# A change to a kernel

A Trainium2 kernel in Tile. Each change is traced through the code before it is run; then its result is given, and at the end why.

## The inputs

From the reference program:

~~~python
D_MODEL = 2048
BATCH = 1
SEQ = 256
DEPTH = 1
A_HEADS = 8
A_HEAD_DIM = 128
A_WIDTH = A_HEADS * A_HEAD_DIM
MOBA_BLOCK = 256
MOBA_TOPK = 3
MOBA_QBLOCK = 64
R_HEADS = 4
R_QK_DIM = 256
R_V_DIM = 512
R_QK_WIDTH = R_HEADS * R_QK_DIM
R_V_WIDTH = R_HEADS * R_V_DIM
R_CHUNK = 256
_FF_RAW = -(-8 * D_MODEL // 3)
D_FF = -(-_FF_RAW // 256) * 256
EPS = 1e-6
SEQ_ALIGN = 256
GLA_HEADS = 4
GLA_DK = 128
GLA_DV = 256
GLA_RANK = 16
GLA_TAU = 16.0
GLA_CHUNK = 64
DIFF_HEADS = 4
DIFF_DQK = 128
DIFF_DV = 2 * DIFF_DQK
Q_BLOCK = 128
D_FF_2 = 5632
CONV_W = 3
GLA_QK = GLA_HEADS * GLA_DK
GLA_V = GLA_HEADS * GLA_DV
DIFF_QK = DIFF_HEADS * 2 * DIFF_DQK
DIFF_V = DIFF_HEADS * DIFF_DV
MIX_WIDTH = GLA_V + DIFF_V
IN_SPLITS = (GLA_QK, GLA_QK, GLA_V, GLA_V, GLA_RANK, DIFF_QK, DIFF_QK, DIFF_V)
IN_COLS = sum(IN_SPLITS)
_drawn_inputs = setup_inputs
def setup_inputs(seed=0):
    out = dict(first_inputs(seed))
    for name, value in second_inputs(seed + 1).items():
        if name != "x":
            out[name + "_2"] = value
    return out
def setup_inputs(seed=0):
    import zlib
    import numpy as np
    out = dict(_drawn_inputs(seed))
    spreads = {}
    factors = {'q_norm': 8.0, 'k_norm': 8.0, 'b_alpha_2': 3.052, 'lambda_q1_2': 8.0, 'conv_b_2': 5.383}
    for name, (base, spread) in spreads.items():
        noise = np.random.default_rng([zlib.crc32(name.encode()), seed]).standard_normal(out[name].shape)
        drawn = base * np.exp(spread * noise) if base else spread * noise
        out[name] = __import__('jax').numpy.asarray(drawn.astype(out[name].dtype))
    for name, factor in factors.items():
        out[name] = (out[name] * factor).astype(out[name].dtype)
    return out
~~~

## The kernel

This version passes the check below.

~~~python
import math
from collections import deque
from contextlib import ExitStack
import numpy as np
import concourse.bass as bass
import concourse.tile as tile
from concourse import bacc, mybir
from concourse.bass_utils import run_bass_kernel_spmd
F32 = mybir.dt.float32
F32R = mybir.dt.float32r
AF = mybir.ActivationFunctionType
ALU = mybir.AluOpType
AX = mybir.AxisListType
P = 128
S = 256
D = 2048
KT = D // P
EPS = 1e-6
FF = 5632
NHF = FF // P // 2
A_HEADS = 8
R_HEADS = 4
G_HEADS = 4
D_HEADS = 4
LEVELS = (1, 2, 4, 8, 16, 32, 64)
NEG = -1.0e30
SC128 = 128 ** -0.5
SLOTS = 15
LEAD_DMA = 5
LEAD_SPLIT = 2
RAW_BUFS = 4
PART_BUFS = 4
ACC_BUFS = 4
class Sched:
    def __init__(self, nc, wpool, blocks):
        self.nc, self.wp, self.blocks = nc, wpool, blocks
        self.n_dma = self.n_split = self.pos = 0
        self.raw, self.parts = {}, {}
        self.now = 0
        self.timed = deque()
        self.work = (deque(), deque())
        self.pre, self.post = [], []
        self.ended = deque()
    def later(self, n, fn):
        self.timed.append((self.now + n, fn))
    @staticmethod
    def cuts(block, n):
        return [slice(0, n)] if block else [slice(0, n // 2), slice(n // 2, n)]
    def load(self, upto):
        while self.n_dma <= min(upto, len(self.blocks) - 1):
            src = self.blocks[self.n_dma]
            n = src.shape[1]
            raw = self.wp.tile([P, 1024], F32, name="wraw", tag="wraw", bufs=RAW_BUFS)
            for c in self.cuts(self.n_dma, n):
                self.nc.sync.dma_start(raw[:, c], src[:, c])
                if self.n_dma == 0:
                    self.between()
            self.raw[self.n_dma] = raw
            self.n_dma += 1
    def split(self, upto):
        nc = self.nc
        while self.n_split <= min(upto, len(self.blocks) - 1):
            n = self.blocks[self.n_split].shape[1]
            raw = self.raw.pop(self.n_split)
            hi = self.wp.tile([P, 1024], F32R, name="whi", tag="whi", bufs=PART_BUFS)
            lo = self.wp.tile([P, 1024], F32R, name="wlo", tag="wlo", bufs=PART_BUFS)
            for c in self.cuts(self.n_split, n):
                nc.scalar.activation(hi[:, c], raw[:, c], AF.Copy)
                nc.vector.tensor_tensor(lo[:, c], raw[:, c], hi[:, c].bitcast(F32), op=ALU.subtract)
                if self.n_split == 0:
                    self.between()
            self.parts[self.n_split] = (hi, lo)
            self.n_split += 1
    def advance(self, g):
        where = next(g, None)
        if where == "pre":
            self.pre.append(g)
        elif where == "post":
            self.post.append(g)
    def take(self, n=1):
        pre, self.pre = self.pre, []
        for g in pre:
            self.advance(g)
        last = self.pos + n - 1
        self.load(last + LEAD_DMA)
        self.split(self.pos + LEAD_SPLIT)
        post, self.post = self.post, []
        for g in post:
            self.advance(g)
        got = [self.parts.pop(self.pos + i) for i in range(n)]
        self.pos += n
        return got
    def end(self, cond, fn, *args):
        self.ended.append((cond, fn, args))
    def drain(self, most=0):
        while self.ended:
            cond, fn, args = self.ended[0]
            if not cond():
                if len(self.ended) <= most:
                    return
                if not self.step():
                    assert self.timed
                    self.run_timed()
                continue
            self.ended.popleft()
            g = fn(*args)
            if g is not None:
                self.advance(g)
    def run_timed(self):
        self.now += 1
        due = [f for n, f in self.timed if n <= self.now]
        self.timed = deque((n, f) for n, f in self.timed if n > self.now)
        for f in due:
            f()
    def tick(self):
        self.run_timed()
        self.step()
    def step(self):
        some = False
        for w in self.work:
            while w:
                try:
                    next(w[0])
                    some = True
                    break
                except StopIteration:
                    w.popleft()
        return some
    def flush(self):
        self.drain()
        while self.timed or self.pre or self.post:
            for g in [*self.pre, *self.post]:
                (self.pre if g in self.pre else self.post).remove(g)
                self.advance(g)
            self.run_timed()
def body(ctx, tc, A, outT):
    nc = tc.nc
    cst = ctx.enter_context(tc.tile_pool(name="cst", bufs=1))
    big = ctx.enter_context(tc.tile_pool(name="big", bufs=SLOTS))
    wpool = ctx.enter_context(tc.tile_pool(name="wpool", bufs=1))
    tmp = ctx.enter_context(tc.tile_pool(name="tmp", bufs=1))
    ps = ctx.enter_context(tc.tile_pool(name="ps", bufs=1, space=bass.MemoryType.PSUM))
    ctx.enter_context(tc.manual_schedule())
    def slot(shape, dt=F32, name="slot"):
        return big.tile(shape, dt, name=name, tag="T8", bufs=SLOTS)
    def t256(name):
        return tmp.tile([P, S], F32, name=name, tag="u", bufs=9)
    def t384(name):
        return tmp.tile([P, 384], F32, name=name, tag="v", bufs=5)
    def t512(name):
        return tmp.tile([P, 512], F32, name=name, tag="w", bufs=3)
    def small(n, name, bufs=2):
        return tmp.tile([P, n], F32, name=name, tag=name, bufs=bufs)
    def mtile():
        return ps.tile([P, 512], F32, name="m", tag="m", bufs=3)
    def const(name, queue=nc.gpsimd):
        src = A[name]
        t = cst.tile(list(src.shape), F32, name="c_" + name, tag="c_" + name)
        queue.dma_start(t, src)
        return t
    def copy(out, in_, scale=None):
        if scale is None:
            nc.scalar.activation(out, in_, AF.Copy)
        else:
            nc.scalar.activation(out, in_, AF.Identity, scale=scale)
    def tt(out, a, b, op):
        nc.vector.tensor_tensor(out, a, b, op=op)
    def stt(out, a, s, b, op0, op1):
        nc.vector.scalar_tensor_tensor(out, a, s, b, op0=op0, op1=op1)
    def halves(dst, src, scale=None):
        copy(dst[:, 0], src, scale)
        hi = dst[:, 0].bitcast(F32)
        if scale is None:
            tt(dst[:, 1], src, hi, ALU.subtract)
        else:
            stt(dst[:, 1], src, scale, hi, ALU.mult, ALU.subtract)
    def total(out, acc):
        t = tmp.tile([P, S], F32, name="t", tag="t", bufs=3)
        copy(t, acc[:, S:])
        tt(out, acc[:, :S], t, ALU.add)
    xin = [slot([P, 8, S], name="xin") for _ in range(2)]
    g_mix = const("norm_mix", nc.scalar)
    ident = const("ident")
    relm = const("relm")
    gains = {n: const(n) for n in ("norm_ffn", "attn_pre_norm_2", "attn_post_norm_2",
                                   "ffn_pre_norm_2", "ffn_post_norm_2", "gla_norm_2", "diff_norm_2",
                                   "qk_norm", "lams", "conv_w_2", "conv_b_2")}
    ones = cst.tile([P, P], F32, name="ones")
    nc.vector.memset(ones, 1.0)
    warm = cst.tile([P, 1], F32, name="warm")
    nc.scalar.activation(warm, ones[:, 0:1], AF.Square)
    neghalf = cst.tile([P, 32], F32, name="neghalf")
    nc.vector.memset(neghalf, -0.5)
    arow = [cst.tile([P, S + 2], F32, name=f"arow{i}", tag=f"arow{i}") for i in range(2)]
    for a in arow:
        nc.vector.memset(a[:, :2], 0.0)
    tasks = []
    def yes():
        return True
    def T(arr, f, nk, rhs, evac, when=yes, order=None):
        ks = order or [list(range(k, min(k + 8, nk))) for k in range(0, nk, 8)]
        tasks.append(("T", [arr[f, :, c[0] * P:(c[-1] + 1) * P] for c in ks], ks, rhs, [evac], when))
    def pair(arr, fs, nk, rhs, evacs, when=yes):
        ks = [list(range(k, min(k + 8, nk))) for k in range(0, nk, 8)]
        tasks.append(("T", [arr[f, :, c[0] * P:(c[-1] + 1) * P] for c in ks for f in fs], ks, rhs, evacs, when))
    def V(arr, g, lhs, evac):
        tasks.append(("V", [arr[g, c].rearrange("p a b -> p (a b)") for c in range(KT // 2)], None, lhs, evac, yes))
    def C(fn):
        tasks.append(("C", [], None, None, fn, yes))
    st = {}
    class Norm:
        def __init__(self, name, n, dim):
            self.name, self.n, self.dim, self.i = name, n, dim, 0
            self.ready = False
        def feed(self, src):
            if self.i == 0:
                self.acc = tmp.tile([P, S], F32, name="nacc", tag="nacc", bufs=1)
                nc.scalar.activation(self.acc, src, AF.Square)
            else:
                sq = tmp.tile([P, S], F32, name="sq", tag="sq", bufs=3)
                nc.scalar.activation(sq, src, AF.Square)
            self.i += 1
            last = self.i == self.n
            if self.i > 1:
                yield "pre"
                tt(self.acc, self.acc, sq, ALU.add)
            if last:
                q.later(1, lambda: self.close(self.acc))
        def close(self, total, wait=2):
            m = mtile()
            for k in range(2):
                nc.tensor.matmul(m[:, k:k + 1], total[:, k * P:(k + 1) * P], ones[:, 0:1], start=True, stop=True)
            ms = small(2, "ms")
            nc.vector.tensor_scalar(ms, m[:, :2], 1.0 / self.dim, EPS, op0=ALU.mult, op1=ALU.add)
            self.r = cst.tile([P, 2], F32, name="r_" + self.name)
            nc.gpsimd.tensor_tensor(self.r, ms, neghalf[:, :2], op=ALU.pow)
            q.later(wait, self.spread)
        def spread(self):
            m = bcast(self.r)
            self.bc_ps = m[:, :S]
            self.bc = tmp.tile([P, S], F32, name="rbc", tag="rbc", bufs=2)
            copy(self.bc, m[:, :S])
            self.ready = True
    nx, n1, n2, nm, n3, nf = [Norm(n, KT, D) for n in ("x", "x1", "x2", "m", "x3", "f")]
    def row_rstd(sqs, dim, out2):
        m = mtile()
        for i, sq in enumerate(sqs):
            for k in range(2):
                nc.tensor.matmul(m[:, k:k + 1], sq[:, k * P:(k + 1) * P], ones[:, 0:1],
                                 start=(i == 0 and k == 0), stop=(i == len(sqs) - 1), skip_group_check=True)
        ms = small(2, "ms")
        nc.vector.tensor_scalar(ms, m[:, :2], 1.0 / dim, EPS, op0=ALU.mult, op1=ALU.add)
        nc.gpsimd.tensor_tensor(out2, ms, neghalf[:, :2], op=ALU.pow)
    def bcast(col2):
        m = mtile()
        for k in range(2):
            nc.tensor.transpose(m[:, k * P:(k + 1) * P], col2[:, k:k + 1].to_broadcast([P, P]), ident)
        return m
    def new_hx(key):
        st[key] = [None] * 4
    def hx_part(key, f):
        if st[key][f // 4] is None:
            st[key][f // 4] = slot([P, 4, 2, S], F32R, name=key)
        return st[key][f // 4][:, f % 4]
    def rhs_of(key):
        return lambda k: st[key][k // 4][:, k % 4]
    hx1 = rhs_of("hx1")
    def alloc(key, shape, n=None, dt=F32):
        def fn():
            st[key] = slot(shape, dt, name=key) if n is None else [slot(shape, dt, name=key) for _ in range(n)]
        C(fn)
    st["qks"] = None
    def qk_evac(key, f, base):
        def evac(acc):
            y = st[key][:, f]
            total(y, acc)
            yield "post"
            sq = tmp.tile([P, S], F32, name="sq", tag="sq", bufs=3)
            nc.scalar.activation(sq, y, AF.Square)
            def stats():
                if st["qks"] is None:
                    st["qks"] = mtile()
                for k in range(2):
                    c = base + 2 * f + k
                    nc.tensor.matmul(st["qks"][:, c:c + 1], sq[:, k * P:(k + 1) * P], ones[:, 0:1],
                                     start=True, stop=True)
            q.later(1, stats)
        return evac
    def raw_evac(key, f):
        return lambda acc: total(st[key][:, f], acc)
    alloc("qa", [P, 8, S])
    alloc("ka", [P, 8, S])
    for f in range(8):
        T(A["w_qa"], f, KT, hx1, qk_evac("qa", f, 0))
    for f in range(8):
        T(A["w_ka"], f, KT, hx1, qk_evac("ka", f, 16))
    def attention():
        yield
        yield
        r = nx.r
        r2 = small(2, "r2")
        tt(r2, r, r, ALU.mult)
        f32t = small(32, "qkf", 1)
        ms = small(32, "qkm", 1)
        tt(ms.rearrange("p (a b) -> p a b", b=2), st["qks"][:, :32].rearrange("p (a b) -> p a b", b=2),
           r2[:, None, :].to_broadcast([P, 16, 2]), ALU.mult)
        nc.vector.tensor_scalar(ms, ms, 1.0 / 128, EPS, op0=ALU.mult, op1=ALU.add)
        nc.gpsimd.tensor_tensor(f32t, ms, neghalf, op=ALU.pow)
        gqk = small(1, "gqk", 1)
        stt(gqk, gains["qk_norm"][:, 0:1], SC128, gains["qk_norm"][:, 1:2], ALU.mult, ALU.mult)
        yield
        yield
        tt(f32t.rearrange("p (a b) -> p a b", b=2), f32t.rearrange("p (a b) -> p a b", b=2),
           r[:, None, :].to_broadcast([P, 16, 2]), ALU.mult)
        yield
        st["oa"] = [slot([P, 4, 2, S], F32R, name="oa") for _ in range(2)]
        for h in range(A_HEADS):
            m = bcast(f32t[:, 16 + 2 * h:18 + 2 * h])
            kh = t256("kh")
            stt(kh, st["ka"][:, h], gqk, m[:, :S], ALU.mult, ALU.mult)
            yield
            pexp = yield from softmax_rows(st["qa"][:, h], kh, f32t[:, 2 * h:2 * h + 2], -(2.0 ** -(h + 1)))
            p, rs = pexp
            nc.vector.tensor_scalar(p[:, :P], p[:, :P], rs[:, 0:1], None, op0=ALU.mult)
            nc.vector.tensor_scalar(p[:, P:], p[:, P:], rs[:, 1:2], None, op0=ALU.mult)
            yield
            pt = transpose_rows(p)
            while ("va", h // 4) not in st:
                yield
            yield
            m = mtile()
            va = st["va"]
            nc.tensor.matmul(m[:, :S], va[:, 0, h * P:(h + 1) * P], pt[:, :S], start=True, stop=False)
            nc.tensor.matmul(m[:, P:S], va[:, 1, h * P:(h + 1) * P], pt[:, S:], start=False, stop=True)
            halves(st["oa"][h // 4][:, h % 4], m[:, :S])
            yield
    def softmax_rows(qT, kT, fq, slope, scale2=None):
        m = mtile()
        nc.tensor.matmul(m[:, :P], qT[:, :P], kT[:, :P], start=True, stop=True)
        nc.tensor.matmul(m[:, P:384], qT[:, P:], kT, start=True, stop=True)
        s = t384("s")
        copy(s[:, :P], m[:, :P], fq[:, 0:1])
        copy(s[:, P:], m[:, P:384], fq[:, 1:2])
        stt(s, relm, slope, s, ALU.mult, ALU.add)
        nmx = small(2, "nmx")
        nc.vector.tensor_reduce(nmx[:, 0:1], s[:, :P], axis=AX.X, op=ALU.max, negate=True)
        nc.vector.tensor_reduce(nmx[:, 1:2], s[:, P:], axis=AX.X, op=ALU.max, negate=True)
        yield
        sums = small(2, "sums", 4)
        nc.scalar.activation(s[:, :P], s[:, :P], AF.Exp, bias=nmx[:, 0:1], accum_out=sums[:, 0:1])
        nc.scalar.activation(s[:, P:], s[:, P:], AF.Exp, bias=nmx[:, 1:2], accum_out=sums[:, 1:2])
        rs = small(2, "rs", 4)
        nc.vector.reciprocal(rs, sums)
        return s, rs
    def transpose_rows(p):
        m = mtile()
        nc.tensor.transpose(m[:, :P], p[:, :P], ident)
        nc.tensor.transpose(m[:, P:S], p[:, P:S], ident)
        nc.tensor.transpose(m[:, S:384], p[:, S:384], ident)
        pt = t384("pt")
        copy(pt, m[:, :384])
        return pt
    C(lambda: q.work[0].append(attention()))
    alloc("va", [P, 2, 1024])
    def v_evac(key, g, norm):
        def evac(accs):
            for k in range(2):
                copy(st[key][:, k, g * 512:(g + 1) * 512], accs[k], norm.r[:, k:k + 1])
            yield "pre"
            yield "pre"
            st[(key, g)] = True
        return evac
    for g in range(2):
        V(A["w_va"], g, hx1, v_evac("va", g, nx))
    alloc("qr", [P, 8, S])
    alloc("kr", [P, 8, S])
    for f in range(8):
        T(A["w_qr"], f, KT, hx1, raw_evac("qr", f))
    for f in range(8):
        T(A["w_kr"], f, KT, hx1, raw_evac("kr", f))
    def vr_evac(g):
        def evac(accs):
            if g % 2 == 0:
                st[f"vr{g // 2}"] = slot([P, 2, 2, 512], name="vr")
            dst = st[f"vr{g // 2}"][:, g % 2]
            for k in range(2):
                sm = small(1, "vsum", 4)
                nc.scalar.activation(dst[:, k], accs[k], AF.Identity, scale=nx.r[:, k:k + 1], accum_out=sm)
                mean = small(1, "vmean", 4)
                nc.vector.tensor_scalar(mean, sm, 1.0 / 512, None, op0=ALU.mult)
                nc.vector.tensor_scalar(dst[:, k], dst[:, k], mean, None, op0=ALU.subtract)
            yield "pre"
            yield "pre"
            st[("vr", g)] = True
        return evac
    def retention():
        dec = slot([P, R_HEADS, 384], name="decay")
        nc.gpsimd.dma_start(dec, A["decay"])
        st["z"] = [None, None]
        r = nx.r
        for h in range(R_HEADS):
            rdec = t384("rdec")
            nc.gpsimd.tensor_tensor(rdec[:, :S], dec[:, h, :S], nx.bc, op=ALU.mult)
            nc.gpsimd.tensor_tensor(rdec[:, S:], dec[:, h, S:], nx.bc[:, P:], op=ALU.mult)
            if h % 2 == 0:
                st["z"][h // 2] = slot([P, 8, S], name="z")
            z = st["z"][h // 2][:, (h % 2) * 4:(h % 2) * 4 + 4]
            yield
            m = mtile()
            qr, kr = st["qr"], st["kr"]
            for c in range(2):
                nc.tensor.matmul(m[:, :S], kr[:, 2 * h + c, :P], qr[:, 2 * h + c, :], start=(c == 0), stop=(c == 1))
            for c in range(2):
                nc.tensor.matmul(m[:, S:384], kr[:, 2 * h + c, P:], qr[:, 2 * h + c, P:],
                                 start=(c == 0), stop=(c == 1))
            it = t384("it")
            stt(it[:, :S], m[:, :S], r[:, 0:1], rdec[:, :S], ALU.mult, ALU.mult)
            stt(it[:, S:], m[:, S:384], r[:, 1:2], rdec[:, S:], ALU.mult, ALU.mult)
            yield
            while ("vr", h) not in st:
                yield
            v = st[f"vr{h // 2}"][:, h % 2]
            sqs = []
            for e2 in range(2):
                m = mtile()
                for e in range(2):
                    c = (2 * e2 + e) * P
                    nc.tensor.matmul(m[:, e * S:(e + 1) * S], v[:, 0, c:c + P], it[:, :S], start=True, stop=False)
                    nc.tensor.matmul(m[:, e * S + P:(e + 1) * S], v[:, 1, c:c + P], it[:, S:], start=False, stop=True)
                copy(z[:, 2 * e2:2 * e2 + 2].rearrange("p a b -> p (a b)"), m)
                sq = t512("sq2")
                nc.scalar.activation(sq, m, AF.Square)
                sqs += [sq[:, :S], sq[:, S:]]
                yield
            rstd = small(2, "rstd")
            row_rstd(sqs, 512, rstd)
            yield
            yield
            m = bcast(rstd)
            tt(z, z, m[:, None, :S].to_broadcast([P, 4, S]), ALU.mult)
            st[("z", h)] = True
            yield
    C(lambda: q.work[0].append(retention()))
    for g in range(4):
        V(A["w_vr"], g, hx1, vr_evac(g))
    def gated(dst_key, z_of, f, n, by_tanh=False):
        def evac(acc):
            g = t256("g")
            total(g, acc)
            tt(g, g, n.bc, ALU.mult)
            yield "post"
            if by_tanh:
                sg = t256("sg")
                nc.scalar.activation(sg, g, AF.Tanh, scale=0.5)
                yield "pre"
                stt(g, sg, 1.0, g, ALU.add, ALU.mult)
                stt(g, g, 0.5, z_of(f), ALU.mult, ALU.mult)
            else:
                nc.scalar.activation(g, g, AF.Silu)
                yield "pre"
                tt(g, g, z_of(f), ALU.mult)
            yield "post"
            if f % 4 == 0:
                st.setdefault(dst_key, []).append(slot([P, 4, 2, S], F32R, name=dst_key))
            halves(st[dst_key][f // 4][:, f % 4], g)
        return evac
    for f in range(16):
        T(A["w_gr"], f, KT, hx1, gated("orr", lambda f: st["z"][f // 8][:, f % 8], f, nx),
          when=lambda h=f // 4: ("z", h) in st)
    def gate_evac(key, func, n):
        def evac(acc):
            g = t256("g")
            total(g, acc)
            tt(g, g, n.bc, ALU.mult)
            yield "post"
            nc.scalar.activation(g, g, func)
            st[key] = g
        return evac
    def attn_out(f):
        def evac(acc):
            y = t256("ma")
            total(y, acc)
            tt(y, y, st.pop(("sa", f)), ALU.mult)
            st[("ma", f)] = y
        return evac
    def ret_out(f):
        def evac(acc):
            y = t256("g")
            total(y, acc)
            tt(y, y, st.pop(("sr", f)), ALU.mult)
            tt(y, y, st.pop(("ma", f)), ALU.add)
            yield "post"
            if f % 4 == 0:
                st.setdefault("mg", []).append(slot([P, 4, 2, S], F32R, name="mg"))
            halves(st["mg"][f // 4][:, f % 4], y)
        return evac
    for f in range(16):
        T(A["w_ga"], f, KT, hx1, gate_evac(("sa", f), AF.Sigmoid, nx))
        T(A["w_gret"], f, KT, hx1, gate_evac(("sr", f), AF.Sigmoid, nx))
        T(A["w_oa"], f, 8, rhs_of("oa"), attn_out(f))
        T(A["w_or"], f, KT, rhs_of("orr"), ret_out(f))
    def load_x(f):
        def fn():
            if f < KT:
                xr = t256("xr")
                nc.gpsimd.dma_start(xr, A["x"][:, f])
                st[("xr", f)] = xr
        return fn
    def wout_evac(f):
        def evac(acc):
            if f == 0:
                st["x1"] = [slot([P, 8, S], name="x1") for _ in range(2)]
                new_hx("hx2")
            y = st["x1"][f // 8][:, f % 8]
            total(y, acc)
            tt(y, y, st.pop(("xr", f)), ALU.add)
            yield "post"
            halves(hx_part("hx2", f), y, gains["norm_ffn"][:, f:f + 1])
            yield from n1.feed(y)
        return evac
    C(load_x(0))
    C(load_x(1))
    for f in range(16):
        C(load_x(f + 2))
        T(A["w_out"], f, KT, rhs_of("mg"), wout_evac(f))
    def act_part(f):
        if f % 4 == 0:
            st["act"].append(slot([P, 4, 2, S], F32R, name="act"))
        return st["act"][f // 4][:, f % 4]
    def ffn_u(n, f):
        def evac(acc):
            u = t256("g")
            total(u, acc)
            tt(u, u, n.bc, ALU.mult)
            while ("gate", f) not in st:
                yield "pre"
            tt(u, u, st.pop(("gate", f)), ALU.mult)
            yield "post"
            halves(act_part(f), u)
        return evac
    def reset_act():
        st["act"] = []
    def x1_add(half, f):
        def evac(acc):
            y = st["x1"][f // 8][:, f % 8]
            u = t256("g")
            total(u, acc)
            tt(y, y, u, ALU.add)
            if half == 1:
                yield "post"
                if f == 0:
                    new_hx("hx3")
                halves(hx_part("hx3", f), y, gains["attn_pre_norm_2"][:, f:f + 1])
                yield from n2.feed(y)
        return evac
    for half in range(2):
        C(reset_act)
        for f in range(NHF):
            T(A["w_f1"], half * NHF + f, KT, rhs_of("hx2"), gate_evac(("gate", f), AF.Silu, n1),
              when=lambda: n1.ready)
            T(A["w_f1"], 2 * NHF + half * NHF + f, KT, rhs_of("hx2"), ffn_u(n1, f), when=lambda: n1.ready)
        for f in range(16):
            T(A["w_f1o"][half], f, NHF, rhs_of("act"), x1_add(half, f))
    hx3 = rhs_of("hx3")
    def scaled_evac(key, f, n):
        def evac(acc):
            y = st[key][:, f]
            total(y, acc)
            tt(y, y, n.bc, ALU.mult)
        return evac
    def ga_evac(acc):
        g = t256("gaT")
        total(g, acc)
        tt(g, g, n2.bc, ALU.mult)
        nc.vector.memset(g[32:33, :], 1.0)
        st["gaT"] = g
        q.work[0].append(gla_scores())
    def gla_scores():
        lmr = slot([P, 12, P], name="lmr")
        nc.gpsimd.dma_start(lmr, A["lm"])
        mk = slot([P, 12, P], name="mk")
        nc.gpsimd.dma_start(mk[:, :8], A["mk"])
        up = mk[:, 8:].rearrange("p a b -> p (a b)")
        nc.gpsimd.dma_start(up, A["w_alpha_up_2"])
        yield
        lm = slot([P, 12, P], F32R, name="lm")
        copy(lm, lmr)
        la = slot([P, 2, 2, 512], F32R, name="la")
        z = [t512("z") for _ in range(2)]
        e = slot([P, 2, 512], name="e")
        for k in range(2):
            m = mtile()
            nc.tensor.matmul(m, st["gaT"][:, k * P:(k + 1) * P], up, start=True, stop=True)
            copy(z[k], m)
            nc.scalar.activation(e[:, k], m, AF.Abs)
            yield
        nc.scalar.activation(e, e, AF.Exp, scale=-1.0)
        yield
        yield
        nc.scalar.activation(e, e, AF.Ln, bias=ones[:, 0:1])
        yield
        yield
        for k in range(2):
            stt(z[k], z[k], 0.0, e[:, k], ALU.min, ALU.subtract)
            yield
            copy(la[:, 0, k], z[k])
            tt(la[:, 1, k], z[k], la[:, 0, k].bitcast(F32), ALU.subtract)
            yield
        st["sct"] = slot([P, G_HEADS, 384], name="sct")
        while "gqk_done" not in st:
            yield
        for h in range(G_HEADS):
            qT, kT = st["gqk"][:, h], st["gqk"][:, 4 + h]
            hs = slice(h * P, (h + 1) * P)
            E = slot([P, 8, S], name="E")
            for c in range(2):
                for k in range(2):
                    m = mtile()
                    mv = lm[:, (4 * (k + 1) if c else 0):(4 * (k + 1) if c else 0) + 4].rearrange("p a b -> p (a b)")
                    nc.tensor.matmul(m, la[:, 0, k, hs], mv, start=True, stop=False)
                    nc.tensor.matmul(m, la[:, 1, k, hs], mv, start=False, stop=True)
                    nc.scalar.activation(E[:, 4 * c:4 * c + 4, k * P:(k + 1) * P],
                                         m.rearrange("p (a b) -> p a b", b=P), AF.Exp)
                yield
            prev = None
            for lev in range(len(LEVELS) + 3):
                if lev == 0:
                    cur = (qT, kT)
                elif lev <= len(LEVELS):
                    ql, kl = t256("Ql"), t256("Kl")
                    nc.gpsimd.tensor_tensor(kl, E[:, lev - 1], kT, op=ALU.mult)
                    tt(ql, E[:, lev - 1], qT, ALU.mult)
                    cur = (ql, kl)
                elif lev == len(LEVELS) + 1:
                    ql = t256("Ql")
                    tt(ql[:, :P], E[:, 7, :P], kT[:, :P], ALU.mult)
                    tt(ql[:, P:], E[:, 7, P:], qT[:, P:], ALU.mult)
                    cur = (ql, None)
                if prev is not None:
                    m = mtile()
                    if prev[1] is None:
                        nc.tensor.matmul(m[:, :P], prev[0][:, :P], prev[0][:, P:], start=True, stop=True)
                        nc.scalar.activation(st["sct"][:, h, P:S], m[:, :P], AF.Copy, scale=SC128)
                    else:
                        for k in range(2):
                            ks = slice(k * P, (k + 1) * P)
                            nc.tensor.matmul(m[:, ks], prev[1][:, ks], prev[0][:, ks], start=True, stop=True)
                        mv = m[:, :S].rearrange("p (a b) -> p a b", a=2)
                        mask = mk[:, lev - 1][:, None, :].to_broadcast([P, 2, P])
                        dst = st["sct"][:, h, :].rearrange("p (a b) -> p a b", b=P)[:, 0:3:2]
                        if lev == 1:
                            tt(dst, mv, mask, ALU.mult)
                        else:
                            x = t256("Ex")
                            xv = x.rearrange("p (a b) -> p a b", a=2)
                            tt(xv, mv, mask, ALU.mult)
                            tt(dst, dst, xv, ALU.add)
                prev = cur
                yield
    T(A["w_ga2"], 0, KT, hx3, ga_evac, when=lambda: n2.ready)
    alloc("gqk", [P, 8, S])
    for f in range(8):
        T(A["w_gqk"], f, KT, hx3, scaled_evac("gqk", f, n2))
    def gqk_done():
        st["gqk_done"] = True
    C(gqk_done)
    alloc("dq", [P, 8, S])
    for f in range(8):
        T(A["w_dq"], f, KT, hx3, raw_evac("dq", f))
    alloc("dk", [P, 8, S])
    for f in range(8):
        T(A["w_dk"], f, KT, hx3, scaled_evac("dk", f, n2))
    def diff():
        pr = small(2, "lamp", 1)
        tt(pr, gains["lams"][:, 0:2], gains["lams"][:, 2:4], ALU.mult)
        yield
        m = mtile()
        nc.tensor.matmul(m[:, :2], ones, pr, start=True, stop=True)
        le = small(2, "lame", 1)
        nc.scalar.activation(le, m[:, :2], AF.Exp)
        nlam = small(1, "nlam", 1)
        lam0 = 0.8 - 0.6 * math.exp(0.0)
        stt(nlam, le[:, 1:2], -lam0, le[:, 0:1], ALU.add, ALU.subtract)
        rsc = small(2, "rsc", 1)
        nc.vector.tensor_scalar(rsc, n2.r, SC128, None, op0=ALU.mult)
        dg = small(2, "dg", 1)
        nc.vector.tensor_scalar(dg, gains["diff_norm_2"], 1.0 - lam0, None, op0=ALU.mult)
        st["ob"] = []
        yield
        for h in range(D_HEADS):
            slope = -(2.0 ** (-8.0 * (h + 1) / D_HEADS))
            pp = []
            for c in range(2):
                pp.append((yield from softmax_rows(st["dq"][:, 2 * h + c], st["dk"][:, 2 * h + c], rsc, slope)))
                yield
            (p1, rs1), (p2, rs2) = pp
            nc.vector.tensor_scalar(rs2, rs2, nlam, None, op0=ALU.mult)
            for sl, k in ((slice(0, P), 0), (slice(P, 384), 1)):
                nc.vector.tensor_scalar(p1[:, sl], p1[:, sl], rs1[:, k:k + 1], None, op0=ALU.mult)
                stt(p1[:, sl], p2[:, sl], rs2[:, k:k + 1], p1[:, sl], ALU.mult, ALU.add)
            yield
            pt = transpose_rows(p1)
            yield
            while ("dv", h // 2) not in st:
                yield
            dv = st["dv"]
            m = mtile()
            for e in range(2):
                c = h * 256 + e * P
                nc.tensor.matmul(m[:, e * S:(e + 1) * S], dv[:, 0, c:c + P], pt[:, :S], start=True, stop=False)
                nc.tensor.matmul(m[:, e * S + P:(e + 1) * S], dv[:, 1, c:c + P], pt[:, S:], start=False, stop=True)
            o = t512("o2").rearrange("p (a b) -> p a b", a=2)
            copy(o.rearrange("p a b -> p (a b)"), m)
            sq = t512("sq2")
            nc.scalar.activation(sq, m, AF.Square)
            yield
            rstd = small(2, "rstd")
            row_rstd([sq[:, :S], sq[:, S:]], 256, rstd)
            yield
            yield
            m = bcast(rstd)
            if h % 2 == 0:
                st["ob"].append(slot([P, 4, 2, S], F32R, name="ob"))
            for e in range(2):
                stt(o[:, e], o[:, e], dg[:, e:e + 1], m[:, :S], ALU.mult, ALU.mult)
                f = 2 * h + e
                halves(st["ob"][f // 4][:, f % 4], o[:, e])
            yield
        st["ob_done"] = True
    def gla_out():
        st["og"] = slot([P, 8, S], name="og")
        for h in range(G_HEADS):
            while ("gv", h // 2) not in st:
                yield
            gv, sct = st["gv"], st["sct"]
            m = mtile()
            for e in range(2):
                c = h * 256 + e * P
                nc.tensor.matmul(m[:, e * S:(e + 1) * S], gv[:, 0, c:c + P], sct[:, h, :S], start=True, stop=False)
                nc.tensor.matmul(m[:, e * S + P:(e + 1) * S], gv[:, 1, c:c + P], sct[:, h, S:], start=False, stop=True)
            o = st["og"][:, 2 * h:2 * h + 2]
            copy(o.rearrange("p a b -> p (a b)"), m)
            sq = t512("sq2")
            nc.scalar.activation(sq, m, AF.Square)
            yield
            rstd = small(2, "rstd")
            row_rstd([sq[:, :S], sq[:, S:]], 256, rstd)
            yield
            yield
            m = bcast(rstd)
            for e in range(2):
                stt(o[:, e], o[:, e], gains["gla_norm_2"][:, e:e + 1], m[:, :S], ALU.mult, ALU.mult)
            st[("og", h)] = True
            yield
    C(lambda: q.work[1].append(diff()))
    alloc("dv", [P, 2, 1024])
    for g in range(2):
        V(A["w_dv"], g, hx3, v_evac("dv", g, n2))
    alloc("gv", [P, 2, 1024])
    C(lambda: q.work[0].append(gla_out()))
    for g in range(2):
        V(A["w_gv"], g, hx3, v_evac("gv", g, n2))
    for f in range(8):
        T(A["w_gg"], f, KT, hx3, gated("og_hl", lambda f: st["og"][:, f], f, n2, by_tanh=True),
          when=lambda h=f // 2: ("og", h) in st)
    def all_mixed():
        q.drain()
        while "ob_done" not in st:
            assert q.step()
    C(all_mixed)
    def mix_rhs(k):
        return st["og_hl"][k // 4][:, k % 4] if k < 8 else st["ob"][k // 4 - 2][:, k % 4]
    def wo2_evac(f):
        def evac(acc):
            if f == 0:
                st["mm"] = [slot([P, 8, S], name="mm") for _ in range(2)]
            y = st["mm"][f // 8][:, f % 8]
            total(y, acc)
            yield "post"
            yield from nm.feed(y)
            yield "post"
            copy(y, y, gains["attn_post_norm_2"][:, f:f + 1])
        return evac
    for f in range(16):
        T(A["w_o_2"], f, KT, mix_rhs, wo2_evac(f), order=[list(range(8, 16)), list(range(8))])
    def post_mix():
        q.flush()
        q.load(q.pos + LEAD_DMA)
        new_hx("hx4")
        st["sq4"] = []
        st["make"] = make_hx4()
        st["made"] = 0
    def make_hx4():
        for i in range(18):
            if i < 16:
                y = st["mm"][i // 8][:, i % 8]
                x = st["x1"][i // 8][:, i % 8]
                tt(y, y, nm.bc_ps, ALU.mult)
                nc.gpsimd.tensor_tensor(x, x, y, op=ALU.add)
            if i in (4, 6):
                q.split(q.pos + i // 2 - 2)
            if i in (9, 13, 17):
                square4((i - 9) // 4)
            if i >= 2:
                f = i - 2
                halves(hx_part("hx4", f), st["x1"][f // 8][:, f % 8], gains["ffn_pre_norm_2"][:, f:f + 1])
                st["made"] = f + 1
                if f == 15:
                    q.work[0].append(stats4())
                yield
    def hx4(k):
        while st["made"] < min(k + 3, 16):
            next(st["make"], None)
        return st["hx4"][k // 4][:, k % 4]
    def square4(i):
        st["sq4"].append(slot([P, 4, S], name="sq4"))
        nc.scalar.activation(st["sq4"][i], st["x1"][i // 2][:, (i % 2) * 4:(i % 2) * 4 + 4], AF.Square)
    def stats4():
        a, b = st["sq4"][:2]
        tt(a, a, b, ALU.add)
        square4(3)
        yield
        c, d = st["sq4"][2:]
        tt(c, c, d, ALU.add)
        tt(a, a, c, ALU.add)
        tt(a[:, :2], a[:, :2], a[:, 2:4], ALU.add)
        tt(a[:, 0], a[:, 0], a[:, 1], ALU.add)
        yield
        n3.close(a[:, 0], 1)
    C(post_mix)
    cw, cb = gains["conv_w_2"], gains["conv_b_2"]
    def conv_a(f, i):
        def evac(acc):
            a = arow[i % 2]
            y = a[:, 2:]
            total(y, acc)
            tt(y, y, n3.bc, ALU.mult)
            yield "post"
            c = t256("g")
            nc.scalar.activation(c, y, AF.Identity, scale=cw[:, 2, f:f + 1], bias=cb[:, f:f + 1])
            stt(c, a[:, 1:S + 1], cw[:, 1, f:f + 1], c, ALU.mult, ALU.add)
            stt(c, a[:, 0:S], cw[:, 0, f:f + 1], c, ALU.mult, ALU.add)
            yield "post"
            nc.scalar.activation(c, c, AF.Gelu_apprx_tanh)
            st[("gate", i)] = c
        return evac
    def f_out(half, f):
        def evac(acc):
            if half == 0:
                if f == 0:
                    st["ff"] = [slot([P, 8, S], name="ff") for _ in range(2)]
                total(st["ff"][f // 8][:, f % 8], acc)
            else:
                y = st["ff"][f // 8][:, f % 8]
                u = t256("g")
                total(u, acc)
                tt(y, y, u, ALU.add)
                yield "post"
                yield from nf.feed(y)
                copy(y, y, gains["ffn_post_norm_2"][:, f:f + 1])
        return evac
    for half in range(2):
        C(reset_act)
        fs = list(range(NHF))
        if half == 0:
            pair(A["w_f2"], (0, 2 * NHF), KT, hx4, [conv_a(0, 0), ffn_u(n3, 0)], when=lambda: n3.ready)
            fs = fs[1:]
        for f in fs:
            T(A["w_f2"], half * NHF + f, KT, rhs_of("hx4"), conv_a(half * NHF + f, f), when=lambda: n3.ready)
            T(A["w_f2"], 2 * NHF + half * NHF + f, KT, rhs_of("hx4"), ffn_u(n3, f), when=lambda: n3.ready)
        for f in range(16):
            T(A["w_f2o"][half], f, NHF, rhs_of("act"), f_out(half, f))
    def finish():
        q.flush()
        for f in range(16):
            y = st["ff"][f // 8][:, f % 8]
            x = st["x1"][f // 8][:, f % 8]
            tt(y, y, nf.bc_ps, ALU.mult)
            if f % 3:
                nc.gpsimd.tensor_tensor(y, y, x, op=ALU.add)
            else:
                tt(y, y, x, ALU.add)
            if f % 2 == 1:
                nc.sync.dma_start(outT[:, f - 1:f + 1], st["ff"][f // 8][:, f % 8 - 1:f % 8 + 1])
    C(finish)
    blocks = [b for t in tasks for b in t[1]]
    q = Sched(nc, wpool, blocks)
    new_hx("hx1")
    loads = iter((range(0, 2), range(2, 6), range(6, 8), range(8, 12), range(12, 16)))
    hxs = iter(range(16))
    def load_x1():
        r = next(loads)
        nc.sync.dma_start(xin[r[0] // 8][:, r[0] % 8:r[-1] % 8 + 1], A["x"][:, r[0]:r[-1] + 1])
    def split_x(n):
        for f in [next(hxs) for _ in range(n)]:
            halves(hx_part("hx1", f), xin[f // 8][:, f % 8], g_mix[:, f:f + 1])
    q.between = load_x1
    q.load(0)
    load_x1()
    load_x1()
    q.load(1)
    load_x1()
    q.load(LEAD_DMA - 1)
    q.between = lambda: split_x(3)
    split_x(2)
    q.split(0)
    q.split(1)
    split_x(8)
    def x_stats():
        yield
        for i in range(4):
            v = xin[i // 2][:, (i % 2) * 4:(i % 2) * 4 + 4]
            nc.scalar.activation(v, v, AF.Square)
            yield
        a, b = xin
        tt(a, a, b, ALU.add)
        yield
        tt(a[:, :4], a[:, :4], a[:, 4:], ALU.add)
        yield
        tt(a[:, :2], a[:, :2], a[:, 2:4], ALU.add)
        tt(a[:, 0], a[:, 0], a[:, 1], ALU.add)
        yield
        nx.close(a[:, 0])
    q.work[0].append(x_stats())
    def acc_tile():
        return ps.tile([P, 512], F32, name="acc", tag="acc", bufs=ACC_BUFS)
    for kind, blks, ks, src, evac, when in tasks:
        if kind == "C":
            evac()
        elif kind == "T":
            q.drain(ACC_BUFS - len(evac))
            accs = [acc_tile() for _ in evac]
            first, last = ks[0][0], ks[-1][-1]
            for chunk in ks:
                src(chunk[0])
                parts = q.take(len(evac))
                for i, k in enumerate(chunk):
                    x = src(k)
                    w = slice(i * P, (i + 1) * P)
                    for acc, (hi, lo) in zip(accs, parts):
                        nc.tensor.matmul(acc, hi[:, w], x.rearrange("p a b -> p (a b)"),
                                         start=(k == first), stop=False, skip_group_check=True)
                        nc.tensor.matmul(acc[:, S:], lo[:, w], x[:, 0],
                                         start=False, stop=(k == last), skip_group_check=True)
                if chunk is ks[-1]:
                    for e, acc in zip(evac, accs):
                        q.end(when, e, acc)
                q.drain(ACC_BUFS)
                q.tick()
        else:
            q.drain(ACC_BUFS - 2)
            accs = [acc_tile() for _ in range(2)]
            for n in range(len(blks)):
                (hi, lo), = q.take()
                for k in range(2):
                    for i in range(2):
                        x = src(2 * n + i)[:, :, k * P:(k + 1) * P]
                        w = slice(i * 512, (i + 1) * 512)
                        b, e = n == 0 and i == 0, n == len(blks) - 1 and i == 1
                        nc.tensor.matmul(accs[k], x[:, 0], hi[:, w], start=b, stop=False)
                        nc.tensor.matmul(accs[k], x[:, 1], hi[:, w], start=False, stop=False)
                        nc.tensor.matmul(accs[k], x[:, 0], lo[:, w], start=False, stop=e)
                if n == len(blks) - 1:
                    q.end(when, evac, accs)
                q.drain(ACC_BUFS)
                q.tick()
    assert not any(q.work) and not q.timed and not q.pre and not q.post
def _consts():
    i = np.arange(S)
    rel = i[:, None] - i[None, :]
    relm = np.where(rel >= 0, rel, -NEG).astype(np.float32)
    relm = np.concatenate([relm[:P, :P], relm[P:]], axis=1)
    decay = np.zeros((P, R_HEADS, 384), np.float32)
    for h in range(R_HEADS):
        lg = math.log(1.0 - 2.0 ** (-5.0 - h))
        d = np.where(rel >= 0, np.exp(lg * np.maximum(rel, 0)), 0.0) * 256 ** -0.5
        decay[:, h, :S] = d.T[:P]
        decay[:, h, S:] = d.T[P:, P:]
    t = np.arange(P)
    lm = np.zeros((P, 12, P), np.float32)
    mk = np.zeros((P, 8, P), np.float32)
    mk[:, 0] = np.eye(P) * SC128
    for n, L in enumerate(LEVELS):
        blk = t // L
        odd = blk % 2 == 1
        start, end = blk * L, blk * L + L - 1
        for c in range(P):
            if odd[c]:
                lm[start[c]:c + 1, n, c] = 1.0 / 16
            else:
                lm[c + 1:end[c] + 1, n, c] = 1.0 / 16
        mk[:, n + 1] = ((blk[None, :] == blk[:, None] + 1) & odd[None, :]) * SC128
    lm[:, 7] = (t[:, None] > t[None, :]) / 16.0
    lm[:, 8:11] = lm[:, 4:7]
    lm[:, 11] = (t[:, None] <= t[None, :]) / 16.0
    return {"ident": np.eye(P, dtype=np.float32), "relm": relm, "decay": decay, "lm": lm, "mk": mk}
def _tblk(w):
    k, f = w.shape
    return np.ascontiguousarray(w.reshape(k // P, P, f // P, P).transpose(2, 1, 0, 3).reshape(f // P, P, k))
def _vblk(w):
    k, f = w.shape
    return np.ascontiguousarray(w.reshape(k // (2 * P), 2, P, f // 512, 512).transpose(3, 0, 2, 1, 4))
def _cols(g):
    return np.ascontiguousarray(g.reshape(-1, P).T)
def _layout(a):
    r = _consts()
    r["x"] = np.ascontiguousarray(a["x"][0].T.reshape(KT, P, S).transpose(1, 0, 2))
    w = a["w_in"][0]
    o = np.cumsum([0, 1024, 1024, 1024, 1024, 1024, 2048, 2048, 2048, 2048])
    for i, (n, f) in enumerate((("w_qa", _tblk), ("w_ka", _tblk), ("w_va", _vblk), ("w_qr", _tblk), ("w_kr", _tblk),
                                ("w_vr", _vblk), ("w_gr", _tblk), ("w_ga", _tblk), ("w_gret", _tblk))):
        r[n] = f(w[:, o[i]:o[i + 1]])
    r["w_oa"] = _tblk(a["w_o_attn"][0])
    r["w_or"] = _tblk(a["w_o_ret"][0])
    r["w_out"] = _tblk(a["w_out"][0])
    r["w_f1"] = _tblk(a["w_ffn_in"][0])
    r["w_f1o"] = np.stack([_tblk(m) for m in np.split(a["w_ffn_out"][0], 2)])
    w = a["w_in_2"][0]
    o = np.cumsum([0, 512, 512, 1024, 1024, 16, 1024, 1024, 1024])
    r["w_gqk"] = _tblk(w[:, :o[2]])
    for i, n, f in ((2, "w_gv", _vblk), (3, "w_gg", _tblk), (5, "w_dq", _tblk), (6, "w_dk", _tblk), (7, "w_dv", _vblk)):
        r[n] = f(w[:, o[i]:o[i + 1]])
    ga = np.zeros((D, P), np.float32)
    ga[:, :16] = w[:, o[4]:o[5]]
    r["w_ga2"] = _tblk(ga)
    up = np.zeros((P, 512), np.float32)
    up[:16] = a["w_alpha_up_2"][0]
    up[32] = a["b_alpha_2"][0]
    r["w_alpha_up_2"] = up
    r["w_o_2"] = _tblk(a["w_o_2"][0])
    r["w_f2"] = _tblk(a["w_ffn_in_2"][0])
    r["w_f2o"] = np.stack([_tblk(m) for m in np.split(a["w_ffn_out_2"][0], 2)])
    for n in ("norm_mix", "norm_ffn", "attn_pre_norm_2", "attn_post_norm_2", "ffn_pre_norm_2", "ffn_post_norm_2",
              "gla_norm_2", "diff_norm_2", "conv_b_2"):
        r[n] = _cols(a[n][0])
    r["conv_w_2"] = np.ascontiguousarray(a["conv_w_2"][0].reshape(3, FF // P, P).transpose(2, 0, 1))
    r["qk_norm"] = np.stack([a["q_norm"][0], a["k_norm"][0]], axis=1)
    r["lams"] = np.stack([a[n][0] for n in ("lambda_q1_2", "lambda_q2_2", "lambda_k1_2", "lambda_k2_2")], axis=1)
    return r
def kernel(**inputs):
    arrays = _layout({n: np.asarray(v) for n, v in inputs.items()})
    nc = bacc.Bacc("TRN2", target_bir_lowering=False, num_devices=1)
    aps = {n: nc.dram_tensor("in_" + n, v.shape, F32, kind="ExternalInput").ap() for n, v in arrays.items()}
    out = nc.dram_tensor("out", (P, KT, S), F32, kind="ExternalOutput").ap()
    with tile.TileContext(nc) as tc, ExitStack() as ctx:
        body(ctx, tc, aps, out)
    r = run_bass_kernel_spmd(nc, [{"in_" + n: v for n, v in arrays.items()}], core_ids=[0])
    got = r.results[0]["out"]
    return np.ascontiguousarray(got.transpose(2, 1, 0).reshape(1, S, D))
~~~

## The check

Each version is built for the chip and then run in the instruction-level simulator with its race detector on. The run must end, and the outputs must be finite and agree with the reference within bounds. A version can fail by a data race, a semaphore race, a deadlock, NaN or inf, wrong values, a read of memory that it has not written, or a refusal by the build. The simulator fills memory that was never written with NaN and refuses most reads of bytes that still belong to an earlier tile. Tile gives a tile its slot at its first write; tiles of one tag take their slots in the order in which the code first writes them, while other ready work may be reordered; a deadlock over slots is found when the kernel is built.

## Change 1, to the kernel above

~~~diff
--- before.py
+++ after.py
@@ -153,10 +153,14 @@
         return tmp.tile([P, n], F32, name=name, tag=name, bufs=bufs)
     def mtile():
         return ps.tile([P, 512], F32, name="m", tag="m", bufs=3)
-    def const(name, queue=nc.gpsimd):
+    late = []
+    def const(name, queue=None):
         src = A[name]
         t = cst.tile(list(src.shape), F32, name="c_" + name, tag="c_" + name)
-        queue.dma_start(t, src)
+        if queue is None:
+            late.append((t, src))
+        else:
+            queue.dma_start(t, src)
         return t
     def copy(out, in_, scale=None):
         if scale is None:
@@ -242,12 +246,10 @@
             copy(self.bc, m[:, :S])
             self.ready = True
     nx, n1, n2, nm, n3, nf = [Norm(n, KT, D) for n in ("x", "x1", "x2", "m", "x3", "f")]
-    def row_rstd(sqs, dim, out2):
+    def row_rstd(sq, dim, out2):
         m = mtile()
-        for i, sq in enumerate(sqs):
-            for k in range(2):
-                nc.tensor.matmul(m[:, k:k + 1], sq[:, k * P:(k + 1) * P], ones[:, 0:1],
-                                 start=(i == 0 and k == 0), stop=(i == len(sqs) - 1), skip_group_check=True)
+        for k in range(2):
+            nc.tensor.matmul(m[:, k:k + 1], sq[:, k * P:(k + 1) * P], ones[:, 0:1], start=True, stop=True)
         ms = small(2, "ms")
         nc.vector.tensor_scalar(ms, m[:, :2], 1.0 / dim, EPS, op0=ALU.mult, op1=ALU.add)
         nc.gpsimd.tensor_tensor(out2, ms, neghalf[:, :2], op=ALU.pow)
@@ -430,10 +432,13 @@
                 copy(z[:, 2 * e2:2 * e2 + 2].rearrange("p a b -> p (a b)"), m)
                 sq = t512("sq2")
                 nc.scalar.activation(sq, m, AF.Square)
-                sqs += [sq[:, :S], sq[:, S:]]
+                sqs.append(sq)
                 yield
+            tt(sqs[0], sqs[0], sqs[1], ALU.add)
+            tt(sqs[0][:, :S], sqs[0][:, :S], sqs[0][:, S:], ALU.add)
+            yield
             rstd = small(2, "rstd")
-            row_rstd(sqs, 512, rstd)
+            row_rstd(sqs[0][:, :S], 512, rstd)
             yield
             yield
             m = bcast(rstd)
@@ -714,8 +719,10 @@
             sq = t512("sq2")
             nc.scalar.activation(sq, m, AF.Square)
             yield
+            tt(sq[:, :S], sq[:, :S], sq[:, S:], ALU.add)
+            yield
             rstd = small(2, "rstd")
-            row_rstd([sq[:, :S], sq[:, S:]], 256, rstd)
+            row_rstd(sq[:, :S], 256, rstd)
             yield
             yield
             m = bcast(rstd)
@@ -743,8 +750,10 @@
             sq = t512("sq2")
             nc.scalar.activation(sq, m, AF.Square)
             yield
+            tt(sq[:, :S], sq[:, :S], sq[:, S:], ALU.add)
+            yield
             rstd = small(2, "rstd")
-            row_rstd([sq[:, :S], sq[:, S:]], 256, rstd)
+            row_rstd(sq[:, :S], 256, rstd)
             yield
             yield
             m = bcast(rstd)
@@ -886,26 +895,27 @@
     blocks = [b for t in tasks for b in t[1]]
     q = Sched(nc, wpool, blocks)
     new_hx("hx1")
-    loads = iter((range(0, 2), range(2, 6), range(6, 8), range(8, 12), range(12, 16)))
+    loads = iter(range(0, 16, 2))
     hxs = iter(range(16))
-    def load_x1():
-        r = next(loads)
-        nc.sync.dma_start(xin[r[0] // 8][:, r[0] % 8:r[-1] % 8 + 1], A["x"][:, r[0]:r[-1] + 1])
+    def load_x1(n=1):
+        for f in [next(loads) for _ in range(n)]:
+            nc.sync.dma_start(xin[f // 8][:, f % 8:f % 8 + 2], A["x"][:, f:f + 2])
     def split_x(n):
         for f in [next(hxs) for _ in range(n)]:
             halves(hx_part("hx1", f), xin[f // 8][:, f % 8], g_mix[:, f:f + 1])
-    q.between = load_x1
+    q.between = lambda: load_x1(2)
     q.load(0)
     load_x1()
-    load_x1()
     q.load(1)
-    load_x1()
+    load_x1(1)
     q.load(LEAD_DMA - 1)
-    q.between = lambda: split_x(3)
+    for t, src in late:
+        nc.sync.dma_start(t, src)
+    q.between = lambda: split_x(4)
+    q.split(0)
     split_x(2)
-    q.split(0)
     q.split(1)
-    split_x(8)
+    split_x(6)
     def x_stats():
         yield
         for i in range(4):
~~~

### Trace

1. Hunks in the diff's order.
   - `const`: with no queue given, the pair `(t, src)` goes to the list `late`. Tags `c_*` in pool `cst` are unchanged.
   - `row_rstd`: takes one `[P, 256]` operand, with two matmuls into `m[:, 0:1]` and `m[:, 1:2]`, each `start=True, stop=True`, tag `m`.
   - `retention`: two `sq2` tiles (tag `w`, 3 buffers) are added and folded, with one more `yield`.
   - `diff` and `gla_out`: one fold of `sq` and one more `yield` each.
   - Prologue: `loads` becomes `iter(range(0, 16, 2))`, and `load_x1(n)` issues n DMAs of two feature tiles each. `between` becomes `load_x1(2)`, and the explicit calls change from three to two. The `late` DMAs go on the sync queue after `q.load(LEAD_DMA - 1)`. The `split_x` counts are rearranged around `q.split(0)`.

2. Deferred constants: is any read before the `late` loop is traced? Between `const` and that loop the body emits memsets of `ones`, `neghalf` and `arow`, the `warm` activation on `ones`, and the weight and x loads. Everything reading `ident`, `relm` or `gains` sits in closures that are appended to `tasks` or run from `q.work` or `q.timed`. `cw, cb = gains[...]` only takes a handle. `g_mix` passes `nc.scalar`, so it is still loaded at once, ahead of the first `halves(hx_part("hx1", f), ..., g_mix[:, f:f + 1])`. The earliest `ident` read is `bcast` in `spread`, which runs in the main loop. The writes come first in program order, and `nc.sync.dma_start(t, src)` writes the same tile objects, so no constant is left empty.

3. `row_rstd`: does the second `start=True` in one bank damage the first column? The Trainium skill's PSUM page says `first_mm` clears bits, not data. Column 0 is complete after its single matmul and is never accumulated again, and column 1 overwrites its own element. `ms` reads both values intact. `Norm.close` has the same form of group, one matmul per column.

4. Retention fold arithmetic. Each `sq2` holds two 256-wide squares, e = 0 and e = 1. `tt(sqs[0], sqs[0], sqs[1], ALU.add)` leaves e0+e2 in columns 0:256 and e1+e3 in 256:512. The next `tt` adds those halves into 0:256. The ones-matmul then sums 128 partitions, giving 4 × 128 = 512 values, matching `dim` 512. The output coincides exactly with input 0, and both inputs span all partitions of SBUF, so they share a start quadrant. The two VectorE operations are dependent, and Tile supplies that wait.

5. Folds in `diff` and `gla_out`: `tt(sq[:, :S], sq[:, :S], sq[:, S:], ALU.add)` sums two 128-feature tiles, 256 values, against `dim` 256. The operands are 256 wide on both sides, both in SBUF, fp32.

6. Slots of tag `w` with the extra yields: can three be held with a fourth asked for? Retention holds two `sq2` tiles per head, whose last readers are the fold and the matmuls traced before the next head. In the mixed phase `diff` holds `o2` and one `sq2`, and `gla_out` holds one `sq2`, three in all. Before `gla_out` takes its next one it has passed `row_rstd`, the last read of its current one. The `z` pair of `gla_scores` belongs to the same serial queue `work[0]` as `gla_out` and is finished with before that generator begins. Each generator's next request therefore follows a last read already traced.

7. Scheduling of the extra yields: do consumers still see their flags? `gated` for `orr` waits on `("z", h) in st` and the GLA gate waits on `("og", h)`. `drain` calls `self.step()` until the condition holds. `all_mixed` steps until `ob_done`. The additional yields only cost ticks.

8. Prologue loads, counted. `loads` yields 0, 2, 4, 6, 8, 10, 12, 14: eight items, each covering tiles f and f+1.
   - `q.load(0)`: block 0 makes `cuts(0, n)` take the else arm, `[slice(0, n // 2), slice(n // 2, n)]`, so there are two trips. `if self.n_dma == 0: self.between()` fires in each. The first gives items 0, 2 (tiles 0–3). The second gives 4, 6 (tiles 4–7). `xin[0]` is full.
   - `load_x1()` with n=1: item 8, `xin[1][:, 0:2]`.
   - `q.load(1)`: `n_dma` is 1, so `between` is not called.
   - `load_x1(1)`: item 10, `xin[1][:, 2:4]`.
   - `q.load(LEAD_DMA - 1)`: `n_dma` runs 2, 3, 4, with no `between`.
   That is six items, tiles 0–11. Items 12 and 14 remain in the iterator.

9. Could a later call consume the last two? `q.between` is replaced by `lambda: split_x(4)`, and no other line calls `load_x1`. The previous code made five calls, two inside `q.load(0)` and three explicit, for five ranges totalling 2+4+2+4+4 = 16 tiles. The new total is 12 tiles. Since `next` on the iterator is never exhausted, no StopIteration exposes the shortfall. Nothing else writes `xin[1][:, 4:8]` before its first read; `load_x` reads `A["x"]` into separate `xr` tiles.

10. Readers of the missing bytes. `q.split(0)` calls `split_x(4)` twice, f = 0–7. Then `split_x(2)` takes f = 8, 9, and `q.split(1)` calls nothing because `n_split` is 1. `split_x(6)` takes f = 10–15. For f = 12, `halves` executes `copy(dst[:, 0], src, scale)` with `src = xin[1][:, 4]`. This ScalarE activation reads 256 fp32 per partition that no instruction has written. f = 13, 14, 15 follow. `x_stats` also squares `xin[1][:, 4:8]` for i = 3.

11. Nature of the failure. `xin` tiles are the first of tag `T8`, so their bytes hold no earlier data; they are the NaN fill. The read is unconditional and occurs in the prologue. Were it let through, NaN would enter `hx1` and `nx.r`, then every projection.

12. Weighing. The folds, constants, PSUM columns and tag `w` close. The prologue leaves a quarter of x unloaded, certain on every schedule, and the first event is the activation for f = 12 reading never-written SBUF. NaN in values is only the consequence of that read. The forecast is a read of unwritten memory.

Verdict before the run: it reads memory that it has not written, or goes out of bounds (chance of passing: 2 in 100).

### Result

The version read memory that it had not written, or went out of bounds.

~~~text
RuntimeError: Attempt to read data for sbuf tensor xin_73 (id: 7) accessed memory that's uninitialized
~~~

## Trying a fix

Steps 8 to 10 found this fault: the uninitialized read of xin_73 matches the tiles 12 to 15 that step 8 leaves unloaded. The repair must issue the last two items of `loads` before `split_x(6)`; the explicit call after `q.load(1)` can take them in order.

~~~diff
--- before.py
+++ after.py
@@ -908,5 +908,5 @@
     load_x1()
     q.load(1)
-    load_x1(1)
+    load_x1(3)
     q.load(LEAD_DMA - 1)
     for t, src in late:
~~~

The two calls inside `q.load(0)` take four items, the next call one and the patched call three: eight items, tiles 0 to 15, so the iterator ends exactly with no StopIteration. The two added DMAs write existing `xin` slots, and the failing version was already built, so no new slot demand arises. The remaining risk is a hidden fault in the folds or the late constants, which the trace finds sound. Chance of passing: 95 in 100.

The patched version passed the check.

The run confirms that with `load_x1(3)` the simulator finishes with outputs within bounds and reports no unwritten read; the patched version was not run on a chip. The patch cures the fault: the missing quarter of x is now loaded. It adds no wait beyond those that the loads need and keeps every part of the change. The folds, the late constants and the PSUM columns passed only together, so no hunk is proven alone.

## Why change 1 failed

The rule that decides it is that every byte read by an activation like this one must have been written earlier. It comes from the check, whose simulator fills unwritten memory with NaN and refuses such reads. Before the change, five calls drew all five ranges, 2 + 4 + 2 + 4 + 4 = 16 tiles, and that match protected these lines. By the code a chip would be harmed too: a quarter of x would be whatever SBUF held, feeding `hx1` and `nx.r` (not run).

The trace in hindsight. Steps 8 and 9 decided it, and step 10 followed the missing tiles to their readers. The patched version keeps the deferred constants, the one-operand `row_rstd`, the folds and the extra yields, so its pass settles those doubts together and for the simulator only. Step 6 did not place the `z` pair of `gla_scores` against `diff`, which runs from `work[1]`; the pass shows no deadlock over tag `w`.

To carry over. When a change alters the pieces that an iterator hands out, the number drawn per call or the calls that draw them, count the items drawn over every call, callbacks included, and compare the tiles covered with the tiles later read. An iterator left partly drawn raises no error.
